# List scheduler that inserts idle-time matmuls on TensorE, and the PSUM bank of the RWKV chain that they share

A Trainium2 kernel in Tile, reviewed for correctness before it was run.

## The reference

~~~python
import jax
import jax.numpy as jnp
from jax import lax
import numpy as np
D_MODEL = 1024
BATCH = 1
SEQ = 256
DEPTH = 4
CTX_LEN = 256
GRID_W = 64
N_DIR = 2
NORM_EPS = 1e-6
HG_HEADS = 4
HG_HEAD_K = 128
HG_HEAD_V = 128
HG_WIDTH = HG_HEADS * HG_HEAD_V
HG_CHUNK = 32
HG_COLS = 5 * HG_WIDTH
RW_HEADS = 8
RW_HEAD = 64
RW_WIDTH = RW_HEADS * RW_HEAD
RW_DECAY_LORA = 64
RW_AAA_LORA = 64
RW_GATE_LORA = 128
RW_GN_EPS = 64e-5
RW_SPLITS = [RW_WIDTH, 2 * RW_WIDTH, 3 * RW_WIDTH,
             3 * RW_WIDTH + N_DIR * RW_DECAY_LORA,
             3 * RW_WIDTH + N_DIR * (RW_DECAY_LORA + RW_AAA_LORA)]
RW_COLS = RW_SPLITS[-1] + RW_GATE_LORA
IN_COLS = HG_COLS + RW_COLS + 2 * D_MODEL
FFN_HIDDEN = -((-8 * D_MODEL) // (3 * 256)) * 256
kernel_name = "hgrn2_rwkv7_gated_hybrid_dit"
def rms_norm(x, g, eps=NORM_EPS):
    xf = x.astype(jnp.float32)
    y = xf * lax.rsqrt(jnp.mean(xf * xf, axis=-1, keepdims=True) + eps)
    return (y * g.astype(jnp.float32)).astype(x.dtype)
def modulate(h, shift, scale):
    return h * (1 + scale) + shift
def adaln_mod(cond, w, b):
    m = (jax.nn.silu(cond) @ w + b)[..., None, :]
    return jnp.split(m, 6, axis=-1)
def grid_shift(p):
    B, T, C = p.shape
    rows = T // GRID_W
    g = p.reshape(B, rows, GRID_W, C // 4, 4)
    left = jnp.pad(g[:, :, :-1, :, 0], ((0, 0), (0, 0), (1, 0), (0, 0)))
    right = jnp.pad(g[:, :, 1:, :, 1], ((0, 0), (0, 0), (0, 1), (0, 0)))
    up = jnp.pad(g[:, :-1, :, :, 2], ((0, 0), (1, 0), (0, 0), (0, 0)))
    down = jnp.pad(g[:, 1:, :, :, 3], ((0, 0), (0, 1), (0, 0), (0, 0)))
    return jnp.stack([left, right, up, down], axis=-1).reshape(B, T, C)
def seq_shift(p):
    B, L, C = p.shape
    g = p.reshape(B, L, C // 2, 2)
    prev = jnp.pad(g[:, :-1, :, 0], ((0, 0), (1, 0), (0, 0)))
    nxt = jnp.pad(g[:, 1:, :, 1], ((0, 0), (0, 1), (0, 0)))
    return jnp.stack([prev, nxt], axis=-1).reshape(B, L, C)
def gla_chunked(k, v, log_f, s0, q):
    T = k.shape[-2]
    n = T // HG_CHUNK
    def blocks(a):
        a = a.reshape(a.shape[:-2] + (n, HG_CHUNK, a.shape[-1]))
        return jnp.moveaxis(a, -3, 0)
    lower = jnp.tril(jnp.ones((HG_CHUNK, HG_CHUNK), dtype=bool))[:, :, None]
    def step(S, xs):
        kc, vc, gc = xs[0], xs[1], xs[2]
        b = jnp.cumsum(gc, axis=-2)
        b_end = b[..., -1:, :]
        S_new = (jnp.swapaxes(jnp.exp(b_end), -1, -2) * S
                 + jnp.einsum('...ck,...cv->...kv', kc * jnp.exp(b_end - b), vc))
        if q is None:
            return S_new, None
        qc = xs[3]
        dec = jnp.exp(jnp.where(lower, b[..., :, None, :] - b[..., None, :, :], -jnp.inf))
        scores = jnp.einsum('...ik,...jk,...ijk->...ij', qc, kc, dec)
        o = (jnp.einsum('...ij,...jv->...iv', scores, vc)
             + jnp.einsum('...ik,...kv->...iv', qc * jnp.exp(b), S))
        return S_new, o
    xs = (blocks(k), blocks(v), blocks(log_f))
    if q is not None:
        xs = xs + (blocks(q),)
    s_final, o = lax.scan(step, s0, xs)
    if q is None:
        return None, s_final
    o = jnp.moveaxis(o, 0, -3)
    return o.reshape(o.shape[:-3] + (T, o.shape[-1])), s_final
def hgrn2_branch(p, lb, norm_g, s0, read):
    B, T, _ = p.shape
    q, f, i, og = jnp.split(p, [HG_WIDTH, 3 * HG_WIDTH, 4 * HG_WIDTH], axis=-1)
    f = f.astype(jnp.float32).reshape(B, T, N_DIR, HG_WIDTH)
    log_f = jnp.logaddexp(jnp.log(lb), jnp.log1p(-lb) + jax.nn.log_sigmoid(f))
    k = (1.0 - lb) * jax.nn.sigmoid(-f)
    heads = lambda a: a.reshape(B, T, HG_HEADS, -1).transpose(0, 2, 1, 3)
    per_dir = lambda a: jnp.stack([heads(a[:, :, 0]), jnp.flip(heads(a[:, :, 1]), axis=2)])
    shared = lambda a: jnp.stack([a, jnp.flip(a, axis=2)])
    v = shared(heads(i.astype(jnp.float32)))
    qd = shared(heads(jax.nn.silu(q.astype(jnp.float32)) * HG_HEAD_K ** -0.5)) if read else None
    o, s_final = gla_chunked(per_dir(k), v, per_dir(log_f), s0, qd)
    if not read:
        return None, s_final
    o = rms_norm(o[0] + jnp.flip(o[1], axis=2), norm_g)
    o = o.transpose(0, 2, 1, 3).reshape(B, T, HG_WIDTH) * jax.nn.silu(og.astype(jnp.float32))
    return o.astype(p.dtype), s_final
def rwkv7_branch(p, shift, rw, s0, read):
    mu, w0, w2, a0, a2, g2, k_k, k_a, r_k, gn_g, gn_b = rw
    B, T, _ = p.shape
    pf = p.astype(jnp.float32)
    pf = pf + mu * (shift(pf) - pf)
    r, k, v, wd, ad, gd = jnp.split(pf, RW_SPLITS, axis=-1)
    w = -jax.nn.softplus(-(w0 + jnp.einsum('btpl,plc->btpc',
                                           jnp.tanh(wd.reshape(B, T, N_DIR, RW_DECAY_LORA)), w2))) - 0.5
    decay = jnp.exp(-jnp.exp(w))
    a = jax.nn.sigmoid(a0 + jnp.einsum('btpl,plc->btpc', ad.reshape(B, T, N_DIR, RW_AAA_LORA), a2))
    kk = (k * k_k).reshape(B, T, RW_HEADS, RW_HEAD)
    kk = (kk / jnp.maximum(jnp.linalg.norm(kk, axis=-1, keepdims=True), 1e-12)).reshape(B, T, RW_WIDTH)
    k_dir = k[:, :, None] * (1 + (a - 1) * k_a)
    b_dir = kk[:, :, None] * a
    def time_major(fwd, bwd):
        s = jnp.stack([fwd, jnp.flip(bwd, axis=1)])
        return s.reshape(N_DIR, B, T, RW_HEADS, RW_HEAD).transpose(2, 0, 1, 3, 4)
    per_dir = lambda t: time_major(t[:, :, 0], t[:, :, 1])
    shared = lambda t: time_major(t, t)
    xs = (per_dir(decay), per_dir(k_dir), per_dir(b_dir), shared(kk), shared(v))
    if read:
        xs = xs + (shared(r),)
    def step(S, xt):
        w_t, k_t, b_t, kk_t, v_t = xt[:5]
        sa = -jnp.einsum('...vk,...k->...v', S, kk_t)
        S = S * w_t[..., None, :] + sa[..., None] * b_t[..., None, :] + v_t[..., None] * k_t[..., None, :]
        if not read:
            return S, None
        return S, jnp.einsum('...vk,...k->...v', S, xt[5])
    s_final, ys = lax.scan(step, s0, xs)
    if not read:
        return None, s_final
    y = (ys[:, 0] + jnp.flip(ys[:, 1], axis=0)).transpose(1, 0, 2, 3)
    mean = jnp.mean(y, axis=-1, keepdims=True)
    var = jnp.mean(jnp.square(y - mean), axis=-1, keepdims=True)
    y = ((y - mean) * lax.rsqrt(var + RW_GN_EPS)).reshape(B, T, RW_WIDTH) * gn_g + gn_b
    hs = (B, T, RW_HEADS, RW_HEAD)
    bonus = jnp.sum(r.reshape(hs) * k_dir.sum(2).reshape(hs) * r_k, axis=-1, keepdims=True) * v.reshape(hs)
    g = jax.nn.sigmoid(gd) @ g2
    return ((y + bonus.reshape(B, T, RW_WIDTH)) * g).astype(p.dtype), s_final
def gated_merge(gates, o_hg, o_rw, proj_a, proj_b, w_out):
    g_hg, g_rw = jnp.split(gates, 2, axis=-1)
    m = jax.nn.sigmoid(g_hg) * (o_hg @ proj_a) + jax.nn.sigmoid(g_rw) * (o_rw @ proj_b)
    return m @ w_out
def ffn_sublayer(x, shift, scale, gate, g_pre, g_post, w1, w2):
    gt, up = jnp.split(modulate(rms_norm(x, g_pre), shift, scale) @ w1, 2, axis=-1)
    return x + gate * rms_norm((jax.nn.silu(gt) * up) @ w2, g_post)
def setup_inputs(seed: int = 0) -> dict:
    key = jax.random.key(seed)
    ks = jax.random.split(key, 26)
    D, L = D_MODEL, DEPTH
    nrm = lambda k, shape, s: jax.random.normal(k, shape, jnp.float32) * s
    return {
        "x": nrm(ks[0], (BATCH, SEQ, D), 1.0),
        "c": nrm(ks[1], (BATCH, D), 1.0),
        "ctx": nrm(ks[2], (BATCH, CTX_LEN, D), 1.0),
        "c_ctx": nrm(ks[3], (D,), 1.0),
        "ada_w": nrm(ks[4], (L, D, 6 * D), 0.5 * D ** -0.5),
        "ada_b": nrm(ks[5], (L, 6 * D), 0.02),
        "norm_g": 1.0 + nrm(ks[6], (L, 4, D), 0.05),
        "w_in": nrm(ks[7], (L, D, IN_COLS), D ** -0.5),
        "hg_lb_logits": 1.0 + nrm(ks[8], (L, N_DIR, HG_WIDTH), 0.5),
        "hg_norm_g": 1.0 + nrm(ks[9], (L, HG_HEAD_V), 0.05),
        "rw_mu": jax.random.uniform(ks[10], (L, RW_COLS), jnp.float32, 0.0, 1.0),
        "rw_w0": jax.random.uniform(ks[11], (L, N_DIR, RW_WIDTH), jnp.float32, -4.0, 0.0),
        "rw_w2": nrm(ks[12], (L, N_DIR, RW_DECAY_LORA, RW_WIDTH), 0.5 * RW_DECAY_LORA ** -0.5),
        "rw_a0": nrm(ks[13], (L, N_DIR, RW_WIDTH), 0.3),
        "rw_a2": nrm(ks[14], (L, N_DIR, RW_AAA_LORA, RW_WIDTH), 0.5 * RW_AAA_LORA ** -0.5),
        "rw_g2": nrm(ks[15], (L, RW_GATE_LORA, RW_WIDTH), RW_GATE_LORA ** -0.5),
        "rw_kk": 0.85 + nrm(ks[16], (L, RW_WIDTH), 0.05),
        "rw_ka": 1.0 + nrm(ks[17], (L, RW_WIDTH), 0.05),
        "rw_rk": nrm(ks[18], (L, RW_HEADS, RW_HEAD), 0.1),
        "rw_gn_g": 1.0 + nrm(ks[19], (L, RW_WIDTH), 0.05),
        "rw_gn_b": nrm(ks[20], (L, RW_WIDTH), 0.02),
        "proj_a": nrm(ks[21], (L, HG_WIDTH, D), HG_WIDTH ** -0.5),
        "proj_b": nrm(ks[22], (L, RW_WIDTH, D), RW_WIDTH ** -0.5),
        "w_out": nrm(ks[23], (L, D, D), D ** -0.5),
        "ffn_w1": nrm(ks[24], (L, D, 2 * FFN_HIDDEN), D ** -0.5),
        "ffn_w2": nrm(ks[25], (L, FFN_HIDDEN, D), FFN_HIDDEN ** -0.5),
    }
def reference(x, c, ctx, c_ctx, ada_w, ada_b, norm_g, w_in, hg_lb_logits, hg_norm_g,
              rw_mu, rw_w0, rw_w2, rw_a0, rw_a2, rw_g2, rw_kk, rw_ka, rw_rk, rw_gn_g, rw_gn_b,
              proj_a, proj_b, w_out, ffn_w1, ffn_w2):
    lb_cum = jnp.cumsum(jax.nn.softmax(hg_lb_logits.astype(jnp.float32), axis=0), axis=0)
    hg_lb = lb_cum - lb_cum[:1]
    B = x.shape[0]
    s_hg0 = jnp.zeros((N_DIR, B, HG_HEADS, HG_HEAD_K, HG_HEAD_V), jnp.float32)
    s_rw0 = jnp.zeros((N_DIR, B, RW_HEADS, RW_HEAD, RW_HEAD), jnp.float32)
    split_cols = lambda p: jnp.split(p, [HG_COLS, HG_COLS + RW_COLS], axis=-1)
    x_ctx = ctx
    for l in range(DEPTH):
        read_ctx = l < DEPTH - 1
        m_lat = adaln_mod(c, ada_w[l], ada_b[l])
        m_ctx = adaln_mod(c_ctx, ada_w[l], ada_b[l])
        rw = (rw_mu[l], rw_w0[l], rw_w2[l], rw_a0[l], rw_a2[l], rw_g2[l], rw_kk[l], rw_ka[l],
              rw_rk[l], rw_gn_g[l], rw_gn_b[l])
        hg_c, rw_c, gt_c = split_cols(modulate(rms_norm(x_ctx, norm_g[l, 0]), m_ctx[0], m_ctx[1]) @ w_in[l])
        hg_x, rw_x, gt_x = split_cols(modulate(rms_norm(x, norm_g[l, 0]), m_lat[0], m_lat[1]) @ w_in[l])
        o_hg_c, s_hg = hgrn2_branch(hg_c, hg_lb[l], hg_norm_g[l], s_hg0, read_ctx)
        o_hg_x, _ = hgrn2_branch(hg_x, hg_lb[l], hg_norm_g[l], s_hg, True)
        o_rw_c, s_rw = rwkv7_branch(rw_c, seq_shift, rw, s_rw0, read_ctx)
        o_rw_x, _ = rwkv7_branch(rw_x, grid_shift, rw, s_rw, True)
        y_x = gated_merge(gt_x, o_hg_x, o_rw_x, proj_a[l], proj_b[l], w_out[l])
        x = x + m_lat[2] * rms_norm(y_x, norm_g[l, 1])
        x = ffn_sublayer(x, m_lat[3], m_lat[4], m_lat[5], norm_g[l, 2], norm_g[l, 3], ffn_w1[l], ffn_w2[l])
        if read_ctx:
            y_c = gated_merge(gt_c, o_hg_c, o_rw_c, proj_a[l], proj_b[l], w_out[l])
            x_ctx = x_ctx + m_ctx[2] * rms_norm(y_c, norm_g[l, 1])
            x_ctx = ffn_sublayer(x_ctx, m_ctx[3], m_ctx[4], m_ctx[5], norm_g[l, 2], norm_g[l, 3],
                                 ffn_w1[l], ffn_w2[l])
    return x
_drawn_inputs = setup_inputs
def setup_inputs(seed=0):
    import zlib
    import numpy as np
    out = dict(_drawn_inputs(seed))
    spreads = {}
    factors = {'hg_lb_logits': 5.977, 'rw_kk': 3.449, 'rw_gn_g': 3.192, 'rw_gn_b': 7.022}
    for name, (base, spread) in spreads.items():
        noise = np.random.default_rng([zlib.crc32(name.encode()), seed]).standard_normal(out[name].shape)
        drawn = base * np.exp(spread * noise) if base else spread * noise
        out[name] = jnp.asarray(drawn.astype(out[name].dtype))
    for name, factor in factors.items():
        out[name] = (out[name] * factor).astype(out[name].dtype)
    return out
~~~

## The kernel before

This version passed the check below.

Parts that the change does not touch are left out, as marked.

~~~python
import heapq
from contextlib import ExitStack, contextmanager
import numpy as np
import concourse.bass as bass
import concourse.tile as tile
from concourse import mybir
F32 = mybir.dt.float32
F32R = mybir.dt.float32r
U8 = mybir.dt.uint8
AF = mybir.ActivationFunctionType
ALU = mybir.AluOpType
PSUM = bass.MemoryType.PSUM
P = 128
D = 1024
NK = 8
T = 512
SEQ = 256
CTX = 256
GW = 64
EPS = 1e-6
GN_EPS = 64e-5
FFN = 2816
NF = FFN // P
IN_COLS = 6528
HG0, RW0, GT0 = 0, 2560, 4480
C = 64
NCH = T // C
EC = float(np.exp(-0.5))
LN2 = float(np.log(2.0))
V_NG, V_AB, V_HG, V_MU, V_W0, V_A0, V_KK, V_KA, V_RK, V_GG, V_GB, NV = (
    0, 32, 80, 81, 96, 104, 112, 116, 120, 124, 128, 132)
PAR = (
    dict(ps=(7, 46.8, 55, 71), pg=1.1, pn=6.3, pc=87.2, pz=185.1,
         hs=(37, 101, 193, 247), hn=28.2, hl=23.9, gs=52.2, gd=53.8),
    dict(ps=(2, 96.8, 165.6, 261), pg=5.4, pn=14.5, pc=160.8, pz=94.6,
         hs=(33, 180, 10, 328), hn=32.1, hl=22.8, gs=8.4, gd=67.2),
)
BIAS = (
    dict(P=0, Z=-10000.0, C=21000.0, H=0, G=-477000.0, A=0),
    dict(P=0, Z=10000.0, C=738000.0, H=2000.0, G=-53000.0, A=-20000.0),
)
PSB = dict(p=4, s=2, c=1, g=1)
ZT = ("wd", "ad", "gd", "rv", "bv", "he", "hX", "hY")
FT = (("SC", 8, 1), ("AR", 4, 1), ("BKT", 4, 1), ("UV", 4, 1), ("X8a", 4, 1), ("X8b", 4, 1), ("S", 2, 1), ("BK", 2, 1),
      ("X4c", 2, 1), ("SS", 2, 1), ("HA", 2, 2), ("HB", 2, 2))
WA = ("hq", "hq", "SF", "PB")
KB = 4
MA = 3
XE = (0, 0, 0, 1, 1, 0, 0, 0)
NPL = (4, 4)
NTL = (2, 1)
EA = (1, 1)
BN = (1, 0)
PN = (0, 0, 0, 0, 0, 0, 0, 0)
LO = (2, 0, 2, 1)
ADA = (0.96, 0.58)
WRB, WSB = 4, 3
B2 = ("HA", "HB", "hq")
DMA_RATE = 300.0
DMA_LAG = 1900.0
LOOK = {('pe', False): 30, ('act', False): 126, ('vec', False): 95, ('pool', False): 0, ('dma', False): 0,
        ('pe', True): 30, ('act', True): 0, ('vec', True): 30, ('pool', True): 0, ('dma', True): 0}
MAXLOOK = 200
WINDOW, COLD = 4096 / 1.2, (0.39, 0.87)
def bias_of(bias, kind):
    return bias[kind[1]].get(kind[0], 0.0) if kind else 0.0
def isc(kind):
    return kind is not None and kind[0] == "C"
class Node:
    head = tail = 0.0
    def __init__(self, engs, calls, preds, costs, load, kind):
        self.engs, self.calls, self.preds, self.costs, self.load, self.kind = engs, calls, preds, costs, load, kind
class Plan:
    ENG = ("pe", "act", "vec", "pool", "dma")
    def __init__(self, nc, tc):
        self.tc, self.nodes, self.tiles, self.tags, self.gang, self.kind = tc, [], {}, {}, None, None
        self.share = 1.0
        self.eng = dict(zip(self.ENG, (nc.tensor, nc.scalar, nc.vector, nc.gpsimd, nc.sync)))
        for name in self.ENG:
            setattr(self, name, Recorder(self, (name,)))
        self.any = Recorder(self, ("vec", "pool"))
    def lo(self, i):
        return self.vec if LO[i] == 2 else self.any if LO[i] else self.pool
    def tile(self, pool, shape, dt, tag, bufs, name):
        if not tag:
            t = pool.tile(shape, dt, name=name)
            self.tiles[t.tensor.name] = ([], [], ())
            return t
        t = pool.tile(shape, dt, tag=tag, name=name, bufs=bufs)
        held = self.tags.setdefault((id(pool), tag), [])
        held.append(t.tensor.name)
        old = self.tiles.pop(held.pop(0)) if len(held) > bufs else ([], [])
        self.tiles[t.tensor.name] = ([], [], {x for x, _ in old[0] + old[1]})
        return t
    @staticmethod
    def region(a):
        ap, off = a.ap, a.offset
        sp = str(a.space)
        if sp.endswith(bass.MemoryType.PSUM):
            return 0, 128, 0, 1
        if sp.endswith("SB"):
            row, n = ap[0]
            p0, off, rest = off // row, off % row, ap[1:]
        else:
            p0, n, rest = 0, 1, ap
        lo = off + sum(min(0, s * (c - 1)) for s, c in rest)
        hi = off + sum(max(0, s * (c - 1)) for s, c in rest) + 1
        return p0, p0 + n, lo, hi
    def together(self, share=1.0):
        @contextmanager
        def group():
            self.gang, self.share = -1, share
            yield
            self.gang, self.share = None, 1.0
        return group()
    def add(self, engs, name, args, kw):
        aps = [x for x in list(args) + list(kw.values()) if hasattr(x, "start_partition")]
        out = kw["out"] if "out" in kw else args[0]
        join = self.gang is not None and self.gang >= 0
        n = self.gang if join else len(self.nodes)
        if self.gang is not None:
            self.gang = n
        preds = set()
        for a in aps:
# ... lines 125 to 129 left out
            preds.update(x for x, q in (writes + reads if a is out else writes)
                         if q[0] < r[1] and r[0] < q[1] and q[2] < r[3] and r[2] < q[3])
            if a is out:
                preds.update(before)
                for k in (writes, reads):
                    k[:] = [(x, q) for x, q in k
                            if not (r[0] <= q[0] and q[1] <= r[1] and r[2] <= q[2] and q[3] <= r[3])]
                writes.append((n, r))
            else:
                reads.append((n, r))
        preds.discard(n)
        b = 4
        for s, c in out.ap:
            b *= c
        costs = [self.cost(e, name, out, args, kw) * self.share for e in engs]
        if join:
            x = self.nodes[n]
            x.calls.append((name, args, kw))
            x.preds |= preds
            x.costs[0] += costs[0]
        else:
            load = b / DMA_RATE if engs[0] == "dma" else 0.0
            if engs[0] == "pe":
                load = args[1].ap[0][1] / P * (0.37 if out.start_partition() and out.shape[0] <= C else 1.0)
            self.nodes.append(Node(engs, [(name, args, kw)], preds, costs, load, self.kind))
        if engs[0] == "pe":
            x, m = self.nodes[n], 1
            for s, c in args[1].ap[1:]:
                m *= c
            if not join:
                x.head = 0.0 if name == "transpose" else m / 1.2
            x.tail = m / 1.2 if m == b // (4 * out.ap[0][1]) and m <= C else 1e9
    @staticmethod
    def cost(eng, name, out, args, kw):
# ... lines 164 to 171 left out
        if eng == "pe":
# ... lines 173 to 176 left out
            if name == "transpose":
                return max(m / 1.2, 107.0)
            if args[1].dtype == F32R:
                return max(n / 2.4, m / 1.2) + 2.5
            if m == n and m <= 64:
                return (0.9 if out.start_partition() else 1.75) * m
            n = 2 * n / 2.4 * (0.44 if n == 512 and out.ap[0][1] == 32 else 1.0)
            return 2 * (max(n, m / 1.2) + 2.5)
        if eng == "act":
            return (51.0 if psum else 93.0) + n * 0.833 + 93.0 * bool(ptr)
        if eng == "vec":
            if name == "memset":
                return n * 1.05
            two = name in ("tensor_scalar", "tensor_copy") and not psum
            return 67.0 + n * (0.53 if two else 1.042) + 61.0 * ptr
        if name == "memset":
            return 35.0 + 0.833 * n
        if name == "tensor_scalar":
            if ptr:
                return 686.0
            ops = str(kw["op0"]) + str(kw.get("op1"))
            return 176.0 + n * (0.8 + (1.7 if "mi" in ops or "max" in ops else 0.0)
                                + (1.66 if kw.get("op1") is not None and "mi" in ops else 0.0))
        return 150.0 + 2.1 * n
    LAG = dict(pe=dict(pe=0.0, act=240.0, vec=240.0, pool=240.0, dma=300.0),
               act=dict(pe=230.0, act=145.0, vec=143.0, pool=170.0, dma=200.0),
               vec=dict(pe=245.0, act=130.0, vec=127.0, pool=130.0, dma=200.0),
               pool=dict(pe=205.0, act=72.0, vec=156.0, pool=97.0, dma=200.0))
    def schedule(self):
        nodes = self.nodes
        N = len(nodes)
        succ = [[] for _ in range(N)]
        need = [0] * N
        for i, x in enumerate(nodes):
            need[i] = len(x.preds)
            for p in x.preds:
                succ[p].append(i)
        rank = [0.0] * N
        for i in range(N - 1, -1, -1):
            x = nodes[i]
            lag = self.LAG.get(x.engs[0])
            m = 0.0
            for s in succ[i]:
                v = rank[s] + (lag[nodes[s].engs[0]] if lag else DMA_LAG + x.load)
                if v > m:
                    m = v
            rank[i] = m + x.costs[0]
        rank = [r + bias_of(BIAS, x.kind) for r, x in zip(rank, nodes)]
        ready = {e: [] for e in self.ENG}
        later = {e: [] for e in self.ENG}
        free = {e: 0.0 for e in self.ENG}
        when = [0.0] * N
        on = [None] * N
        bus = 0.0
        edge, busy, cold = WINDOW, 0.0, True
        tail = 1e9
        def release(i):
            for e in nodes[i].engs:
                heapq.heappush(later[e], (when[i], i))
        for i in range(N):
            if not need[i]:
                release(i)
        order = []
        while len(order) < N:
            best = None
            for e in self.ENG:
                while ready[e] and on[ready[e][0][1]]:
                    heapq.heappop(ready[e])
                while later[e] and on[later[e][0][1]]:
                    heapq.heappop(later[e])
                if ready[e]:
                    t = free[e]
                elif later[e]:
                    t = max(free[e], later[e][0][0])
                else:
                    continue
                if best is None or t < best[0]:
                    best = (t, e)
            t, e = best
            while later[e] and later[e][0][0] <= t:
                _, i = heapq.heappop(later[e])
                if not on[i]:
                    heapq.heappush(ready[e], (-rank[i], i))
            if ready[e] and later[e] and later[e][0][0] <= t + MAXLOOK:
                r0 = -ready[e][0][0]
                m = min((x for x in later[e] if x[0] <= t + MAXLOOK and rank[x[1]] > r0 + 2000.0 and not on[x[1]]
                         and x[0] <= t + LOOK[e, isc(nodes[x[1]].kind)]), default=None)
                if m is not None and m[0] + 1e-6 < t + nodes[ready[e][0][1]].costs[0]:
                    free[e] = m[0]
                    continue
            _, i = heapq.heappop(ready[e])
            x = nodes[i]
            on[i] = e
            c = x.costs[x.engs.index(e)]
            if e == "pe":
                if t <= free[e]:
                    c += max(0.0, x.head - tail)
                tail = x.tail
                while t >= edge:
                    cold = busy < (COLD[1] if cold else COLD[0]) * WINDOW
                    busy = max(0.0, free[e] - edge) if free[e] > edge else 0.0
                    edge += WINDOW
                if cold:
                    c *= 2.0
                busy += (min(t + c, edge) - t) * x.load
            end = t + c
            free[e] = end
            order.append((t, i))
            if e == "dma":
                bus = max(bus, t) + x.load
            for s in succ[i]:
                r = bus + DMA_LAG if e == "dma" else end + self.LAG[e][nodes[s].engs[0]]
                if r > when[s]:
                    when[s] = r
                need[s] -= 1
                if not need[s]:
                    release(s)
        order.sort()
        self.when, self.on = order, on
        return max(free.values())
    def emit(self):
        self.schedule()
        with self.tc.manual_schedule():
            for _, i in self.when:
                for name, args, kw in self.nodes[i].calls:
                    getattr(self.eng[self.on[i]], name)(*args, **kw)
class Recorder:
    def __init__(self, plan, engs):
        self.plan, self.engs = plan, engs
    def __getattr__(self, op):
        return lambda *a, **k: self.plan.add(self.engs, op, a, k)
def body(ctx, tc, xT, cc, ada_w, w_in, rw_lo, rw_g2, proj_a, proj_b, w_out, ffn_w1, ffn_w2,
# ... lines 309 to 312 left out
    cst = ctx.enter_context(tc.tile_pool(name="cst", bufs=1))
    prm = ctx.enter_context(tc.tile_pool(name="prm", bufs=1))
    wrp = ctx.enter_context(tc.tile_pool(name="wrp", bufs=1))
    wsp = ctx.enter_context(tc.tile_pool(name="wsp", bufs=1))
    hp = ctx.enter_context(tc.tile_pool(name="hp", bufs=1))
    sp = ctx.enter_context(tc.tile_pool(name="sp", bufs=1))
    pss = ctx.enter_context(tc.tile_pool(name="pss", bufs=1, space=PSUM))
    drp = ctx.enter_context(tc.tile_pool(name="drp", bufs=1, space=bass.MemoryType.DRAM))
    ld = mybir.InstLoadActFuncSet(name=nc.get_next_instruction_name(), act_func_set_id=6,
                                  engine=mybir.EngineType.Activation, ins=[], outs=[])
    nc.scalar.add_instruction(ld)
    def st(tag, shape, dt=F32, bufs=1):
        return plan.tile(sp, shape, dt, tag, 2 if tag in B2 else bufs, tag)
    def const(ap, dt=F32, name=None):
        t = plan.tile(cst, list(ap.shape), dt, None, 1, name)
        dma.dma_start(t, ap)
        return t
    ident = const(c_id, name="ident")
    bones = plan.tile(cst, [P, P], F32R, None, 1, "bones")
    bof = st("BK", [P, P])
    dma.dma_start(bof, c_bo)
    vec.tensor_copy(bones, bof)
    scm = plan.tile(cst, [P, P], mybir.dt.bfloat16, None, 1, "scm")
    scf = st("UV", [P, P])
    dma.dma_start(scf, c_sc)
    vec.tensor_copy(scm, scf)
    shm = const(c_sh, name="shm")
    rmk = plan.tile(cst, [P, T], mybir.dt.bfloat16, None, 1, "rmk")
    vec.memset(rmk, 1.0)
    vec.memset(rmk[:, 0:T:C], 0.0)
    ones = plan.tile(cst, [P, P], F32R, None, 1, "ones")
    onef = st("X4c", [P, P])
    vec.memset(onef, 1.0)
    vec.tensor_copy(ones, onef)
    def sps(tag="s"):
        return plan.tile(pss, [P, 512], F32, tag, PSB[tag], tag + "_ps")
    hgf = st("SS", [P, 6, C])
    dma.dma_start(hgf, c_hg)
    hgm = plan.tile(cst, [P, 6, C], U8, None, 1, "hgm")
    vec.tensor_copy(hgm, hgf)
    def load_x(src, t0):
        xs = st("XS", [P, NK, T])
        dma.dma_start(xs[:, :, t0:T], src[:, t0:T].rearrange("(k p) t -> p k t", p=P))
        return xs
    xs = load_x(xT, 0)
    xd = xT
    cpad = st("ep", [P, NK, 64])
    cs0, cs1, cpad = cpad[:, :, 32:34], cpad[:, :, 34:36], cpad[:, :, 0:32]
    dma.dma_start(cs0, cc)
    cvec = plan.tile(cst, [P, NK, 2], F32, None, 1, "cvec")
    vec.memset(cpad, 0.0)
    act.activation(cs1, cs0, AF.Exp, scale=-1.0)
    pool.tensor_scalar(out=cs1, in0=cs1, scalar1=1e18, scalar2=None, op0=ALU.min)
    act.activation(cs1, cs1, AF.Ln, bias=1.0)
    act.activation(cs1, cs1, AF.Exp, scale=-1.0)
    vec.tensor_tensor(out=cvec, in0=cs0, in1=cs1, op=ALU.mult)
    vec.tensor_copy(cpad[:, :, 0:2], cvec)
    lbx = st("S", [P, 12, 4, 8])
    lbt = lbx[:, 0]
    dma.dma_start(lbt, lbl)
    mx, sm = lbx[:, 1, 0, :], lbx[:, 1, 1, :]
    vec.tensor_tensor(out=mx, in0=lbt[:, 0, :], in1=lbt[:, 1, :], op=ALU.max)
    vec.tensor_tensor(out=mx, in0=mx, in1=lbt[:, 2, :], op=ALU.max)
    vec.tensor_tensor(out=mx, in0=mx, in1=lbt[:, 3, :], op=ALU.max)
    for l in range(4):
        vec.tensor_tensor(out=lbt[:, l, :], in0=lbt[:, l, :], in1=mx, op=ALU.subtract)
# ... lines 379 to 390 left out
    la = plan.tile(cst, [P, 4, 8], F32, None, 1, "la")
    l1m = plan.tile(cst, [P, 4, 8], F32, None, 1, "l1m")
    ldf = plan.tile(cst, [P, 4, 8], F32, None, 1, "ldf")
# ... lines 394 to 397 left out
    TINY = 2.0 ** -60
    vec.tensor_scalar(out=t1, in0=lbt, scalar1=TINY, scalar2=None, op0=ALU.max)
    act.activation(t1, t1, AF.Ln)
    vec.tensor_scalar(out=t2, in0=lbt, scalar1=2.0 ** -124, scalar2=2.0 ** 60, op0=ALU.max, op1=ALU.mult)
    vec.tensor_scalar(out=t2, in0=t2, scalar1=2.0, scalar2=None, op0=ALU.min)
    act.activation(t2, t2, AF.Ln)
    vec.tensor_scalar(out=t2, in0=t2, scalar1=-60.0 * LN2, scalar2=None, op0=ALU.add)
# ... lines 405 to 410 left out
    vec.tensor_scalar(out=t1, in0=lbt, scalar1=-1.0, scalar2=1.0, op0=ALU.mult, op1=ALU.add)
    vec.tensor_scalar(out=t2, in0=t1, scalar1=2.0 ** -30, scalar2=None, op0=ALU.max)
    act.activation(t2, t2, AF.Ln)
    vec.tensor_scalar(out=t3, in0=t1, scalar1=0.0, scalar2=-1e30, op0=ALU.is_le, op1=ALU.mult)
    vec.tensor_tensor(out=l1m, in0=t2, in1=t3, op=ALU.add)
    vec.tensor_tensor(out=ldf, in0=l1m, in1=la, op=ALU.subtract)
    pms = [None] * depth
    ada = dict(acc=0.0, rate=0.0, done=0, end=0, lo=pool)
    def load_split(src, k0, nk, c0, ncol, place=None):
        raw = plan.tile(wrp, [P, nk, ncol], F32, "wr", WRB, "wr")
        dma.dma_start(raw, src[k0 * P:(k0 + nk) * P, c0:c0 + ncol].rearrange("(k p) c -> p k c", p=P))
        if place is None:
            hi = plan.tile(wsp, [P, nk, ncol], F32R, "wh", WSB, "wh")
            lo = plan.tile(wsp, [P, nk, ncol], F32R, "wl", WSB, "wl")
        else:
            hi, lo = place[k0 // KB]
        act.activation(hi, raw, AF.Copy)
        ada["lo"].tensor_tensor(out=lo, in0=raw, in1=hi.bitcast(F32), op=ALU.subtract)
        ada["acc"] += ada["rate"] * KB / 4
        while ada["acc"] >= 1.0:
            ada["acc"] -= 1.0
            ada_to(ada["end"], 6, 1)
        return hi, lo
    def mm3(ps, wh, wl, xh, xl, first, last):
        pe.matmul(ps, wl, xh, start=first, stop=False)
        pe.matmul(ps, wh, xh, start=False, stop=False)
        pe.matmul(ps, wh, xl, start=False, stop=last)
    def split_to(hi, lo, src):
        act.activation(hi, src, AF.Copy)
        vec.tensor_tensor(out=lo, in0=src, in1=hi.bitcast(F32), op=ALU.subtract)
    def psum2(w, src, hi, lo, rg=slice(0, T), tag="s"):
        act.activation(hi[:, rg], src[:, rg], AF.Copy)
        plan.any.tensor_tensor(out=lo[:, rg], in0=src[:, rg], in1=hi[:, rg].bitcast(F32), op=ALU.subtract)
        ps = sps(tag)
        pe.matmul(ps[:, rg], w, hi[:, rg], start=True, stop=False)
        pe.matmul(ps[:, rg], w, lo[:, rg], start=False, stop=True)
        return ps
    def spots(tile):
        t = tile.rearrange("p a (k c) -> p a k c", k=KB)
        return [(t[:, 0], t[:, 1]), (t[:, 2], t[:, 3])]
    def weights(src, nk, c0, place):
        return [w for k0 in range(0, nk, KB) for w in zip(*(
            [t[:, k, :] for k in range(min(KB, nk - k0))] for t in load_split(src, k0, min(KB, nk - k0), c0, P, place)))]
    def proj(src, nk, c0, xh, xl, t0, place=None):
        ps = sps("p")
# ... lines 456 to 461 left out
        for k0 in range(0, nk, KB):
            n = min(KB, nk - k0)
            wh, wl = load_split(src, k0, n, c0, P)
            for k in range(n):
# ... lines 466 to 475 left out
    def norms(xs, t0, post=None, pre=None):
# ... lines 477 to 509 left out
        if pre:
            A, B = pre
            hh = plan.tile(hp, [P, NK, T], F32R, "hh", 1, "hh")
            hl = plan.tile(hp, [P, NK, T], F32R, "hl", 1, "hl")
# ... lines 514 to 543 left out
    def load_params(l):
        vv = plan.tile(prm, [P, NV], F32, "vv", 2, "vv")
        dma.dma_start(vv, vecs[l])
        md = plan.tile(prm, [P, 48, 2], F32, "md", 1, "md")
        pr = plan.tile(prm, [P, 6, NK, 2], F32, "pr", 2, "pr")
# ... lines 549 to 643 left out
    def layer(l, pm, xs, xd, hh, hl):
# ... lines 645 to 664 left out
        od = plan.tile(drp, [D, T], F32, None, 1, f"od{l}")
# ... lines 666 to 688 left out
        MX = st("XS", [P, NK * T])
        SC = st("SC", [P, 2, NCH, 2, P])
        BKT = st("BKT", [P, 2, NCH, P])
        UV = st("UV", [P, 2, NCH, 2, C])
        ZA = st("AR", [P, 2, NCH, 2, C])
        SX = st("S", [P, 1024])
        S = SX[:, 0:512].rearrange("p (d s c) -> p d s c", d=2, s=4)
        ar3 = MX[:, 0:3072].rearrange("p (w d s c) -> p d s w c", w=3, d=2, s=NCH)
        LT = MX[:, 3072:4096]
        ep = st("ep", [P, NCH * (C + 1)]).rearrange("p (c j) -> p c j", j=C + 1)
        flags, share = {}, {}
        def rw_pair(p):
            yield ("at", par["ps"][p])
            yield lambda: p == 0 or ("prep", p - 1) in flags
            TA = st("X8a", [P, 4, T])
            TB = st("X8b", [P, 4, T])
# ... lines 705 to 707 left out
            TC = st("X4c", [P, 2, T])
# ... lines 709 to 748 left out
            for d in range(2):
# ... lines 750 to 756 left out
                if d:
                    TD = st("BK", [P, 2, T])
# ... lines 759 to 776 left out
                BK = (TD if d else TB[:, 0:2, :]).rearrange("p a (b x j) -> p (a b) x j", x=2, j=C)
# ... lines 778 to 810 left out
            for s4 in range(0, NCH, 4):
# ... lines 812 to 817 left out
                for d in range(2):
# ... lines 819 to 843 left out
                    for g in range(2):
                        pv = ps[hd[g], 0:2 * P].rearrange("p (a h c) -> p a h c", a=2, h=2)
                        for h in range(2):
                            act.activation(UV[hd[1 - h], d, s4 + g:s4 + 4:2, h, :], pv[:, :, h, :], AF.Copy)
                    yield 1
            flags["grp", p] = 1
# ... lines 850 to 853 left out
            vec.scalar_tensor_tensor(out=ks[:, rg], in0=r[:, rg], scalar=v1(V_RK, p), in1=ks[:, rg], op0=ALU.mult,
                                     op1=ALU.mult)
            if BN[last]:
                ps = psum2(bones, ks, *parts(), rg)
            else:
                ps = sps()
                pe.matmul(ps[:, rg], bones.bitcast(F32), ks[:, rg], start=True, stop=True)
            bv = st("bv", [P, T])
            vec.tensor_tensor(out=bv[:, rg], in0=ps[:, rg], in1=v[:, rg], op=ALU.mult)
            share[p] += (bv,)
            flags["prep", p] = 1
        def rw_solve(p):
            yield lambda: ("za" if EA[last] else "grp", p) in flags
            yield lambda: p == 0 or ("sol", p - 1) in flags
            yield ("at", par["ps"][p] + par["pz"])
            z, o = C * (p % 2), C - C * (p % 2)
            za = ZA.rearrange("p d s h c -> p (d s h) c")
            ZZ = za[z:z + C]
# ... lines 872 to 890 left out
            for hf in range(2):
                ps = sps()
                for i in range(16):
                    n = hf * 16 + i
                    pe.matmul(ps[z + 32:z + C, i * 32:(i + 1) * 32], Zq[0][:, n, 32:C], T1[:, n, :], start=True,
                              stop=True)
                act.activation(Hs[:, hf * 16:hf * 16 + 16, :],
                               ps[z + 32:z + C].rearrange("p (a c) -> p a c", a=16), AF.Copy)
                yield 1.5
            for hf in range(2):
                ps = sps()
                for i in range(16):
                    n = hf * 16 + i
                    pe.matmul(ps[z:z + 32, i * 32:(i + 1) * 32], Hs[:, n, :], Zq[1][:, n, 32:C], start=True, stop=True)
                act.activation(Zq[0][:, hf * 16:hf * 16 + 16, 32:C],
                               ps[z:z + 32].rearrange("p (a c) -> p a c", a=16), AF.Copy)
                yield 1.5
            flags["sol", p] = 1
        def rw_chain(p):
            yield lambda: ("grp", p) in flags and ("sol", p) in flags
            yield ("at", par["ps"][p] + par["pc"])
            yield lambda: p == 0 or ("gn", p - 1) in flags
            rg = slice(t0, T)
            ARt, pcs = share[p][0:2]
            z0 = hd[p % 2]
            y = st("y", [P, T])
            lg = st("lg", [P, P])
            dma.dma_start(lg, rw_g2[l, :, p * P:(p + 1) * P])
            Rs = SX[z0, 768:1024]
            for s in range(NCH):
                ps = sps("c")
                pu = ps[z0, 0:256]
                with plan.together():
                    for d in range(2):
                        for h in range(2):
                            pe.matmul(pu[:, (2 * d + h) * C:(2 * d + h + 1) * C], SC[:, d, s, h, 0:C],
                                      UV[:, d, s, h, :], start=True, stop=True)
                act.activation(Rs, pu, AF.Copy)
                with plan.together():
                    for d in range(2):
                        for h in range(2):
                            pe.matmul(ps[hd[h], d * C:(d + 1) * C], ZA[z0, d, s, h, :],
                                      Rs[:, (2 * d + h) * C:(2 * d + h + 1) * C], start=True, stop=True)
                for h in range(2):
                    act.activation(UV[hd[h], :, s, h, :], ps[hd[h], 0:2 * C].rearrange("p (d c) -> p d c", d=2),
                                   AF.Copy)
                yield 1
                if s < NCH - 1:
                    with plan.together():
                        for d in range(2):
                            for h in range(2):
                                pe.matmul(ps[hd[h], 256 + d * C:256 + (d + 1) * C],
                                          BKT[:, d, s, h * C:(h + 1) * C], UV[:, d, s, h, :], start=True, stop=True)
                    s0p = [None, None]
                    if s:
# ... lines 946 to 949 left out
                    def update(dst, d, r):
                        po, pc = ps[r, 256 + d * C:256 + (d + 1) * C], pcs[r, d, s:s + 1]
                        if s:
                            vec.scalar_tensor_tensor(out=dst, in0=po, scalar=pc, in1=s0p[d][r], op0=ALU.mult,
                                                     op1=ALU.add)
                        else:
                            vec.tensor_scalar(out=dst, in0=po, scalar1=pc, scalar2=None, op0=ALU.mult)
                    for d in range(2):
                        for h in range(2):
                            update(UV[hd[h], d, s + 1, h, :], d, hd[h])
                    for d in range(2):
                        update(S[:, d, (s + 1) % 4, :], d, slice(0, P))
                    yield 1
                if s % 4 < 2 or last and s < 4:
                    flags["chain", p] = s
                    continue
                ns = (s - 1, s) if s % 4 == 2 else (s - 3, s)
                steps = []
                for i, n in enumerate(ns):
                    sb = 3 - n if n < 4 else 11 - n
                    steps += [(0, i, 0, n), (0, i, 1, sb)] + [(1, i, 0, n)] * (n > 0) + [(1, i, 1, sb)] * (sb > 0)
                steps.sort()
                fin = {i: x for x in steps for i in (x[1],)}
                with plan.together(0.75):
                    for x in steps:
                        st_, i, d, n = x
                        for h in range(2):
                            po = ps[hd[h], 384 + i * C:384 + (i + 1) * C]
                            if st_:
                                w, a = S[hd[h], d, n % 4, :], ARt[hd[h], d, n, 1, :]
                            else:
                                w, a = UV[:, d, n, h, :], SC[:, d, n, h, C:P]
                            pe.matmul(po, w, a[:, ::-1] if d else a, start=x == steps[0], stop=fin[i] == x,
                                      skip_group_check=True)
                st_ = ns[1] - ns[0]
                act.activation(y.rearrange("p (n c) -> p n c", c=C)[:, ns[0]:ns[1] + 1:st_],
                               ps[:, 384:512].rearrange("p (n c) -> p n c", c=C), AF.Copy)
                flags["chain", p] = s
                yield 1
            yield lambda: ("prep", p) in flags
            bv = share[p][2]
            ps = sps()
            pe.matmul(ps[:, rg], bones.bitcast(F32), y[:, rg], start=True, stop=True)
            vec.scalar_tensor_tensor(out=y[:, rg], in0=ps[:, rg], scalar=-1.0 / C, in1=y[:, rg], op0=ALU.mult,
                                     op1=ALU.add)
            yield 2
            sq = SX[:, 0:T]
            act.activation(sq[:, rg], y[:, rg], AF.Square)
            ps = sps()
            pe.matmul(ps[:, rg], bones.bitcast(F32), sq[:, rg], start=True, stop=True)
            rs = rstd_of(ps, t0, 1.0 / C, GN_EPS, sq)
            yield 3
            vec.tensor_tensor(out=y[:, rg], in0=y[:, rg], in1=rs[:, rg], op=ALU.mult)
            vec.tensor_scalar(out=y[:, rg], in0=y[:, rg], scalar1=v1(V_GG, p), scalar2=v1(V_GB, p), op0=ALU.mult,
                              op1=ALU.add)
            vec.tensor_tensor(out=y[:, rg], in0=y[:, rg], in1=bv[:, rg], op=ALU.add)
            ps = sps()
            pe.matmul(ps[:, rg], lg, gd[:, rg], start=True, stop=True)
            vec.tensor_tensor(out=y[:, rg], in0=y[:, rg], in1=ps[:, rg], op=ALU.mult)
            dma.dma_start(od[512 + p * P:512 + (p + 1) * P, rg], y[:, rg])
            flags["gn", p] = 1
        def hg_head(e):
            rg = slice(t0, T)
            yield ("at", par["hs"][e])
            yield lambda: e < 2 or ("hg", e - 2) in flags
            HA, HB = st("HA", [P, 2, T]), st("HB", [P, 2, T])
            SB, PF = HA[:, 0, :], HA[:, 1, :]
            SF, PB = HB[:, 0, :], HB[:, 1, :]
            for d, lf, kx in ((0, PF, SF), (1, SB, PB)):
# ... lines 1019 to 1023 left out
                act.activation(e1, e1, AF.Ln, bias=1.0)
                vec.scalar_tensor_tensor(out=e1, in0=psf, scalar=0.0, in1=e1, op0=ALU.min, op1=ALU.subtract)
                vec.scalar_tensor_tensor(out=kx, in0=e1, scalar=l1m[:, l, ci:ci + 1], in1=psf, op0=ALU.add,
                                         op1=ALU.subtract)
# ... lines 1028 to 1030 left out
                vec.tensor_scalar(out=e1, in0=e1, scalar1=l1m[:, l, ci:ci + 1], scalar2=la[:, l, ci:ci + 1],
                                  op0=ALU.add, op1=ALU.max)
                vec.tensor_tensor(out=lf, in0=e1, in1=lf, op=ALU.add)
                yield 9
# ... lines 1035 to 1037 left out
            vec.tensor_tensor(out=q[:, rg], in0=q[:, rg], in1=psq[:, rg], op=ALU.mult)
            if last:
                pool.memset(q[:, 0:256], 0.0)
            yield 7
            yield ("at", par["hs"][e] + par["hn"])
            yield lambda: e == 0 or ("hg", e - 1) in flags
            X, Y = st("hX", [P, T]), st("hY", [P, T])
# ... lines 1045 to 1048 left out
            vc = st("he", [P, T])
            act.activation(vc, psv, AF.Copy)
            vt = st("vt", [P, 4, P])
            ps = sps("g")
            for c in range(4):
                pe.transpose(ps[:, c * P:(c + 1) * P], vc[:, c * P:(c + 1) * P], ident)
            act.activation(vt, ps.rearrange("p (c t) -> p c t", c=4), AF.Copy)
            yield 6
            pso = proj(win, NK, 2048 + e * P, hh, hl, t0)
# ... lines 1058 to 1060 left out
            yield 6
            c0 = 2 if last else 0
            AT, AC = st("nacc", [P, 4, P]), st("SS", [P, 4, C])
            def score(h, xx, yy):
                ps = sps("g")
                with plan.together():
                    for c in range(c0, 4):
                        for g in range(2):
                            o, x = c * P + g * C, c * P + (g ^ (h == C)) * C
                            pe.matmul(ps[hd[g], c * C:(c + 1) * C], yy[:, o:o + C], xx[:, x:x + C], start=True,
                                      stop=True)
                return ps[:, 0:4 * C].rearrange("p (c t) -> p c t", c=4)[:, c0:4, :]
            ps = score(0, q, Y)
            act.activation(AC[:, c0:4, :], ps, AF.Copy)
            for lev in range(7):
                h = 1 << lev
# ... lines 1077 to 1085 left out
                if h == C:
                    for g in range(2):
                        act.activation(AT[hd[g], c0:4, hd[1 - g]], ps[hd[g]], AF.Copy)
                else:
                    vec.copy_predicated(AC[:, c0:4, :], hgm[:, lev, :].unsqueeze(1).to_broadcast([P, 4 - c0, C]), ps)
                if lev == 5:
                    for g in range(2):
                        pool.tensor_copy(AT[hd[g], c0:4, hd[g]], AC[hd[g], c0:4, :])
                for t, o, two in ((HB, T + 2 * h - 1, 1 - T - 2 * h), (HA, h, T - 1)):
                    r = both(t, 0, T + h)
# ... lines 1096 to 1108 left out
            KT = [t.rearrange("p (c t) -> p c t", c=4) for t in (SF, PB)]
            for d, src in ((0, SF), (1, PB)):
                ps = sps("g")
                for c in range(4):
                    pe.transpose(ps[:, c * P:(c + 1) * P], src[:, c * P:(c + 1) * P], ident)
                act.activation(KT[d], ps.rearrange("p (c t) -> p c t", c=4), AF.Copy)
            yield 4
            SS = st("SS", [P, 2, 4, P])
# ... lines 1117 to 1157 left out
        gts = plan.tile(drp, [2 * D, T], F32, None, 1, f"gts{l}")
# ... lines 1159 to 1268 left out
        if NTL[1] and not last:
            un = [plan.tile(hp, [P, NF, P], F32R, t, 1, t) for t in ("hh", "hl")]
# ... lines 1271 to 1278 left out
        dst = out if last else plan.tile(drp, [D, T], F32, None, 1, f"xd{l}")
# ... lines 1280 to 1323 left out
def layout(inp):
    f = {k: np.asarray(v) for k, v in inp.items()}
    L = f["ada_w"].shape[0]
# ... lines 1327 to 1342 left out
def kernel(**inputs):
# ... lines 1344 to 1347 left out
    aps = {n: nc.dram_tensor(n, a.shape, mybir.dt.from_np(a.dtype), kind="ExternalInput").ap()
           for n, a in arrays.items()}
    out = nc.dram_tensor("out_0_dram", (D, SEQ), F32, kind="ExternalOutput").ap()
# ... lines 1351 to 1355 left out
~~~

## The change

The change keeps the TensorE clock warm by filling idle stretches of the planned PE timeline with dummy 128×128 matmuls of `ident` against itself. The scheduler tracks a decaying utilisation figure, `use`. It adds a filler of `FILL` ns wherever the gap before the next PE node is at least `FMIN` and `use` is below `FUSE`. The fillers write columns 384:512 of the chain's PSUM bank, which becomes one persistent tile, `cbank`. The chain's read-out moves from those columns to 128:256, so the results are meant to be unchanged.

~~~diff
--- before.py
+++ after.py
@@ -1,5 +1,6 @@
 import heapq
+import math
 from contextlib import ExitStack, contextmanager
 import numpy as np
 import concourse.bass as bass
 import concourse.tile as tile
@@ -61,8 +62,9 @@
 LOOK = {('pe', False): 30, ('act', False): 126, ('vec', False): 95, ('pool', False): 0, ('dma', False): 0,
         ('pe', True): 30, ('act', True): 0, ('vec', True): 30, ('pool', True): 0, ('dma', True): 0}
 MAXLOOK = 200
 WINDOW, COLD = 4096 / 1.2, (0.39, 0.87)
+FILL, FMIN, FUSE = 216.0, 300.0, 0.85
 def bias_of(bias, kind):
     return bias[kind[1]].get(kind[0], 0.0) if kind else 0.0
 def isc(kind):
     return kind is not None and kind[0] == "C"
@@ -73,9 +75,9 @@
 class Plan:
     ENG = ("pe", "act", "vec", "pool", "dma")
     def __init__(self, nc, tc):
         self.tc, self.nodes, self.tiles, self.tags, self.gang, self.kind = tc, [], {}, {}, None, None
-        self.share = 1.0
+        self.share, self.filler = 1.0, None
         self.eng = dict(zip(self.ENG, (nc.tensor, nc.scalar, nc.vector, nc.gpsimd, nc.sync)))
         for name in self.ENG:
             setattr(self, name, Recorder(self, (name,)))
         self.any = Recorder(self, ("vec", "pool"))
@@ -229,16 +231,32 @@
         on = [None] * N
         bus = 0.0
         edge, busy, cold = WINDOW, 0.0, True
         tail = 1e9
+        use, last, fills = 0.0, 0.0, 0
+        def turn(t):
+            nonlocal edge, busy, cold, use, last
+            while t >= edge:
+                cold = busy < (COLD[1] if cold else COLD[0]) * WINDOW
+                busy = max(0.0, last - edge) if last > edge else 0.0
+                edge += WINDOW
+            if t > last:
+                use *= math.exp((last - t) / WINDOW)
+                last = t
+        def spent(t, c, load):
+            nonlocal busy, use, last
+            busy += (min(t + c, edge) - t) * load
+            w = math.exp(-c / WINDOW)
+            use = use * w + load * (1.0 - w)
+            last = t + c
         def release(i):
             for e in nodes[i].engs:
                 heapq.heappush(later[e], (when[i], i))
         for i in range(N):
             if not need[i]:
                 release(i)
         order = []
-        while len(order) < N:
+        while len(order) < N + fills:
             best = None
             for e in self.ENG:
                 while ready[e] and on[ready[e][0][1]]:
                     heapq.heappop(ready[e])
@@ -271,15 +289,22 @@
             if e == "pe":
                 if t <= free[e]:
                     c += max(0.0, x.head - tail)
                 tail = x.tail
-                while t >= edge:
-                    cold = busy < (COLD[1] if cold else COLD[0]) * WINDOW
-                    busy = max(0.0, free[e] - edge) if free[e] > edge else 0.0
-                    edge += WINDOW
+                f = free[e]
+                while self.filler and t - f >= FMIN and use < FUSE:
+                    turn(f)
+                    d = 2.0 * FILL if cold else FILL
+                    nodes.append(Node(("pe",), [self.filler], set(), [FILL], 1.0, None))
+                    on.append("pe")
+                    order.append((f, len(nodes) - 1))
+                    fills += 1
+                    spent(f, d, 1.0)
+                    f += d
+                turn(t)
                 if cold:
                     c *= 2.0
-                busy += (min(t + c, edge) - t) * x.load
+                spent(t, c, x.load)
             end = t + c
             free[e] = end
             order.append((t, i))
             if e == "dma":
@@ -343,9 +368,13 @@
     ones = plan.tile(cst, [P, P], F32R, None, 1, "ones")
     onef = st("X4c", [P, P])
     vec.memset(onef, 1.0)
     vec.tensor_copy(ones, onef)
+    cbank = plan.tile(pss, [P, 512], F32, None, 1, "c_ps")
+    plan.filler = ("matmul", (cbank[:, 384:512], ident, ident), dict(start=True, stop=True))
     def sps(tag="s"):
+        if tag == "c":
+            return cbank
         return plan.tile(pss, [P, 512], F32, tag, PSB[tag], tag + "_ps")
     hgf = st("SS", [P, 6, C])
     dma.dma_start(hgf, c_hg)
     hgm = plan.tile(cst, [P, 6, C], U8, None, 1, "hgm")
@@ -973,18 +1002,18 @@
                 with plan.together(0.75):
                     for x in steps:
                         st_, i, d, n = x
                         for h in range(2):
-                            po = ps[hd[h], 384 + i * C:384 + (i + 1) * C]
+                            po = ps[hd[h], 128 + i * C:128 + (i + 1) * C]
                             if st_:
                                 w, a = S[hd[h], d, n % 4, :], ARt[hd[h], d, n, 1, :]
                             else:
                                 w, a = UV[:, d, n, h, :], SC[:, d, n, h, C:P]
                             pe.matmul(po, w, a[:, ::-1] if d else a, start=x == steps[0], stop=fin[i] == x,
                                       skip_group_check=True)
                 st_ = ns[1] - ns[0]
                 act.activation(y.rearrange("p (n c) -> p n c", c=C)[:, ns[0]:ns[1] + 1:st_],
-                               ps[:, 384:512].rearrange("p (n c) -> p n c", c=C), AF.Copy)
+                               ps[:, 128:256].rearrange("p (n c) -> p n c", c=C), AF.Copy)
                 flags["chain", p] = s
                 yield 1
             yield lambda: ("prep", p) in flags
             bv = share[p][2]
~~~

## The check

The check is the build for the chip, then a run in the instruction-level simulator with its race detector on. The run must end, and the outputs must be finite and agree with the reference within bounds. The ways it can end:

A. it passes
B. a data race: two accesses to the same memory (SBUF, PSUM or DRAM) that nothing orders, a PSUM bank conflict among them
C. a semaphore race: a wait that different increments can meet, or an increment or clear that is not ordered with a wait and can change what the wait sees
D. deadlock or hang: instructions wait on each other for ever, whether the build finds the cycle, the simulator stops, or the run times out
E. NaN or inf turns up in an output or on the way
F. wrong values: finite, but they differ from the reference by more than the check allows
G. a read of memory that was never written or still holds another tile's data, or an access out of bounds
H. the build refuses the kernel: no space, an operand or instruction that the hardware rules do not allow, or a check of the builder such as low-precision accumulation
I. the chip stops the program with an error

## The review, before the run

**PSUM space.** `PSB` asks for 4+2+1+1 = 8 banks. `cbank` takes the single bank of tag "c", and `sps("c")` no longer allocates. The total is still 8, so this is safe.

**Columns of the chain bank.** Within a trip, `pu` uses 0:256 on `z0`, and the ZA products use 0:128. The BKT products use 256:384, and the read-out now uses 128:256. `act.activation(Rs, pu, AF.Copy)` drains `pu` before the ZA products, whose copies feed the `UV` that the read-out consumes. `region` returns `0, 128, 0, 1` for PSUM, so the plan orders every write of the bank that passes through `Plan.add` against the other accesses that do. The next trip's `pu` therefore waits for the copy of 128:256. Safe.

**Accumulation bits.** A filler has `start=True`, which clears the written-bits of the whole 2 KiB bank in all four quadrants (the Trainium skill, PSUM page). The only multi-matmul group in this bank is the read-out. It sits inside `plan.together(0.75)`, so it is one node whose calls are emitted back to back, and no filler can land inside it. A filler between the group and its copy clears bits but leaves the data. Safe.

**Collisions and cycles.** Fillers have no preds in the plan, but Tile sees them as real instructions and serialises their accesses to this bank with those of other engines in emission order; against the chain's matmuls they get queue order only, which is enough here because a filler uses all 128 rows. One total order gives no cycle. Safe for races and deadlock.

**Bookkeeping.** `nodes` and `on` grow together, and the loop bound is `N + fills`. A cold filler of 432 ns may overrun `t` by at most 132 ns, which affects only the model. Safe.

**First trip of the filler loop.** Fillers are created with an empty pred set: `Node(("pe",), [self.filler], set(), ...)`. They read `ident`, which is filled by the DMA in `const(c_id, name="ident")`. Nothing in `schedule` makes a filler wait for that DMA.

At the first PE node, `free["pe"]` should still be 0. Every visible early PE use needs DMA data, and `DMA_LAG` is 1900, so `t` is at least about 1900. `use` is 0. The test `t - f >= FMIN and use < FUSE` is therefore true at f = 0. Fillers are appended at 0, 432, 864 and so on.

`order.sort()` places the first one at (0.0, N), after real nodes at 0.0 but before anything later. To be emitted ahead of it, the DMA of `ident` would have to issue at exactly 0.0. DMAs issue one at a time by rank.

`ident` carries 65536/300 = 218 ns of load plus the lag ahead of its first transpose. `cc` carries the same lag, then the Exp, min, Ln, Exp and multiply chain and the projection behind it. `xs` carries about 7000 ns of load. Both should outrank `ident`. Unless the omitted DMA issue cost is zero, `ident` is issued at a positive time.

The first `matmul(cbank[:, 384:512], ident, ident)` then precedes the first write of `ident` in program order. Tile derives waits from that order. It would make the DMA wait for the filler's read, not the reverse. The filler reads a tile with no writer, and possibly no slot yet.

The product is never consumed, so outputs could survive if such a read were tolerated. In the simulator the bytes are NaN, and the builder may object earlier.

**Least trusted:** the filler loop at f = 0, with no earliest time tied to the load of `ident`. What remains uncertain is the omitted DMA cost and which tool objects first.

**Numerics.** The moved read-out performs the same operations, and no real operand changes.

Chances: A 21, B 2, C 1, D 4, E 12, F 3, G 45, H 11, I 1.

Forecast: G.

## The result

The version read memory that it had not written, or went out of bounds.

~~~text
RuntimeError: Attempt to read data for sbuf tensor ident_79 (id: 6) accessed memory that's uninitialized
~~~

## The repair

A later version passed the same check. Against the failing version:

~~~diff
--- before.py
+++ after.py
@@ -70,19 +70,19 @@
     return kind is not None and kind[0] == "C"
 class Node:
     head = tail = 0.0
     def __init__(self, engs, calls, preds, costs, load, kind):
         self.engs, self.calls, self.preds, self.costs, self.load, self.kind = engs, calls, preds, costs, load, kind
 class Plan:
     ENG = ("pe", "act", "vec", "pool", "dma")
     def __init__(self, nc, tc):
         self.tc, self.nodes, self.tiles, self.tags, self.gang, self.kind = tc, [], {}, {}, None, None
-        self.share, self.filler = 1.0, None
+        self.share, self.filler, self.needs = 1.0, None, None
         self.eng = dict(zip(self.ENG, (nc.tensor, nc.scalar, nc.vector, nc.gpsimd, nc.sync)))
         for name in self.ENG:
             setattr(self, name, Recorder(self, (name,)))
         self.any = Recorder(self, ("vec", "pool"))
     def lo(self, i):
         return self.vec if LO[i] == 2 else self.any if LO[i] else self.pool
     def tile(self, pool, shape, dt, tag, bufs, name):
         if not tag:
             t = pool.tile(shape, dt, name=name)
@@ -226,19 +226,19 @@
         rank = [r + bias_of(BIAS, x.kind) for r, x in zip(rank, nodes)]
         ready = {e: [] for e in self.ENG}
         later = {e: [] for e in self.ENG}
         free = {e: 0.0 for e in self.ENG}
         when = [0.0] * N
         on = [None] * N
         bus = 0.0
         edge, busy, cold = WINDOW, 0.0, True
         tail = 1e9
-        use, last, fills = 0.0, 0.0, 0
+        use, last, fills, since = 0.0, 0.0, 0, 1e18
         def turn(t):
             nonlocal edge, busy, cold, use, last
             while t >= edge:
                 cold = busy < (COLD[1] if cold else COLD[0]) * WINDOW
                 busy = max(0.0, last - edge) if last > edge else 0.0
                 edge += WINDOW
             if t > last:
                 use *= math.exp((last - t) / WINDOW)
                 last = t
@@ -285,34 +285,36 @@
             _, i = heapq.heappop(ready[e])
             x = nodes[i]
             on[i] = e
             c = x.costs[x.engs.index(e)]
             if e == "pe":
                 if t <= free[e]:
                     c += max(0.0, x.head - tail)
                 tail = x.tail
                 f = free[e]
-                while self.filler and t - f >= FMIN and use < FUSE:
+                while f >= since and t - f >= FMIN and use < FUSE:
                     turn(f)
                     d = 2.0 * FILL if cold else FILL
                     nodes.append(Node(("pe",), [self.filler], set(), [FILL], 1.0, None))
                     on.append("pe")
                     order.append((f, len(nodes) - 1))
                     fills += 1
                     spent(f, d, 1.0)
                     f += d
                 turn(t)
                 if cold:
                     c *= 2.0
                 spent(t, c, x.load)
             end = t + c
             free[e] = end
             order.append((t, i))
+            if i == self.needs:
+                since = end
             if e == "dma":
                 bus = max(bus, t) + x.load
             for s in succ[i]:
                 r = bus + DMA_LAG if e == "dma" else end + self.LAG[e][nodes[s].engs[0]]
                 if r > when[s]:
                     when[s] = r
                 need[s] -= 1
                 if not need[s]:
                     release(s)
@@ -365,18 +367,19 @@
     rmk = plan.tile(cst, [P, T], mybir.dt.bfloat16, None, 1, "rmk")
     vec.memset(rmk, 1.0)
     vec.memset(rmk[:, 0:T:C], 0.0)
     ones = plan.tile(cst, [P, P], F32R, None, 1, "ones")
     onef = st("X4c", [P, P])
     vec.memset(onef, 1.0)
     vec.tensor_copy(ones, onef)
     cbank = plan.tile(pss, [P, 512], F32, None, 1, "c_ps")
     plan.filler = ("matmul", (cbank[:, 384:512], ident, ident), dict(start=True, stop=True))
+    plan.needs = plan.tiles[ident.tensor.name][0][0][0]
     def sps(tag="s"):
         if tag == "c":
             return cbank
         return plan.tile(pss, [P, 512], F32, tag, PSB[tag], tag + "_ps")
     hgf = st("SS", [P, 6, C])
     dma.dma_start(hgf, c_hg)
     hgm = plan.tile(cst, [P, 6, C], U8, None, 1, "hgm")
     vec.tensor_copy(hgm, hgf)
     def load_x(src, t0):
~~~

## Which parts matter

Each of these was run through the same check:

- the repair without its part at lines 79 to 79 (from `self.share, self.filler = 1.0, None`) of the failing version: passed the check
- the repair without its part at lines 235 to 235 (from `use, last, fills = 0.0, 0.0, 0`) of the failing version: passed the check
- the repair without its part at lines 310 to 310 (from `if e == "dma":`) of the failing version: passed the check
- the repair without its part at lines 374 to 374 (from `def sps(tag="s"):`) of the failing version: passed the check
- only the part of the repair at lines 79 to 79 (from `self.share, self.filler = 1.0, None`) of the failing version: read memory that it had not written, or went out of bounds, as before
- only the part of the repair at lines 235 to 235 (from `use, last, fills = 0.0, 0.0, 0`) of the failing version: read memory that it had not written, or went out of bounds, as before

## Why

**The fault.** The filler is a matmul that reads `ident` twice: `(cbank[:, 384:512], ident, ident)`. The scheduler creates it with no predecessors: `nodes.append(Node(("pe",), [self.filler], set(), [FILL], 1.0, None))`. It never passes through `Plan.add`, which would have found the DMA in `const(c_id, name="ident")` as the writer. Its only gates are a gap of at least `FMIN` (300 ns), `use` below `FUSE`, and a filler being set.

**Order of events.** `free` starts at 0.0 for every engine, so the first PE node normally finds `f = 0`. If its operands come by DMA, its time `t` is at least `DMA_LAG`, 1900. `use` is 0.0, so the loop runs.

The array starts cold, so each filler lasts 432 ns. With `t` near 1900, fillers go in at 0, 432, 864 and 1296; at 1728 the gap left is 172, which is too short. By then `use` has reached about 0.40, below 0.85, so it stops nothing. The real `t` is not printed.

`order.sort()` then merges fillers and real nodes by time. The load of `ident` has a planned issue time of its own. Unless that time is exactly 0.0, the filler at 0.0 is emitted before it. `emit` runs under `manual_schedule()`, so this order is program order. Tile derives waits from it: at the filler's read there is no earlier writer to wait for, and the later DMA waits for the read instead. TensorE therefore reads bytes that nothing has written. The tool says so: "sbuf tensor ident_79 (id: 6) accessed memory that's uninitialized".

**The repair.** The new condition is `while f >= since and t - f >= FMIN and use < FUSE`. `since` starts at 1e18 and becomes the end of the `ident` load when the scheduler places that node. `plan.needs` holds the load's node number, taken from the tile's write list. A filler then starts at or after the planned end of that DMA's issue, so it sorts behind it and Tile gives it a real wait. `since` is the end of issue, not arrival, and that suffices because only program order has to be right.

**What the runs of parts decide.**
- Without `self.needs = None` the check passes; the body sets `plan.needs` anyway.
- Without the initial `since` it passes too. The loop test would otherwise hit an unset local, so by the code the `ident` load is placed before the first PE node.
- Without the lines that set `since = end`, or without `plan.needs = ...`, it passes. By the code, `since` then stays at 1e18 and no filler is ever emitted. These two passes show that removing the fillers is enough, and that the moved chain columns do no harm in this check. They do not preserve the feature.
- Adding only the `needs` field, or only the initial `since`, fails as before.

The line common to every passing variant is the `f >= since` test. Dropping it alone was not run. With the assignments in place it is a cure, not a silencing: later fillers stay possible and are ordered.

**Not settled:** the issue time of the `ident` load (its cost lines are left out), how many fillers came before it, and how many the repaired version emits.

## On a chip

Probably no wrong output, by the printed code: columns 384:512 of `cbank` have no visible reader after the change. The Trainium skill's page on PSUM says that a `first_mm` matmul clears written-bits but not data, and the read-out, the visible multi-matmul sequence in this bank, opens with a `start` in each partition half and is planned as one node, so no filler falls inside it. TensorE would multiply whatever bytes lay in SBUF, and the load of `ident` would wait behind the fillers; neither was run on a chip.

## The review in hindsight

The review was right. The step that decided it was running the filler loop once from the initial state: `free["pe"]` at 0, `use` at 0 and an empty pred set, then asking where `order.sort()` puts a node at 0.0 relative to the DMA of `ident`. It also reasoned that Tile would make the DMA wait for the read and not the reverse; the message fits this, since it shows that the read ran before the tile was written.

It gave the outcome 45 and named two open points. One was the DMA issue cost, which is left out, so it could not prove that the load of `ident` issues after 0.0. That caution was fair. The other was which tool would object first, and the run settled that the read itself was reported.

## What to carry to other kernels

When a scheduler invents instructions that skip its dependency recorder, list each operand and find what places its first write earlier in the emitted order; a result that nobody reads does not make the operand reads legal. Run such an insertion loop from its initial state, since the first idle gap can start before the loads that the inserted work needs have issued. When parts of a repair are tested one by one, check whether a passing variant still has the feature on: here two of them pass because, by the code, they emit no filler at all.
